# A change to a kernel

A Trainium2 kernel in raw Bass. Each change is traced through the code before it is run; then its result is given, and at the end why.

## The inputs

From the reference program:

~~~python
D_MODEL = 1024
BATCH = 1
SEQ = 512
DEPTH = 1
DEC_BATCH = 8
DEC_SEQ = 1
PAST_LEN = 4096
PAGE_SIZE = 128
D_A = D_MODEL
H_A = 8
DK_A = D_A // H_A
DV_A = D_A // H_A
D_B = D_MODEL
P_B = 64
H_B = D_B // P_B
N_STATE = 128
G_B = 2
CONV_W = 4
D_CONV_A = 2 * D_A
D_CONV_B = D_B + 2 * G_B * N_STATE
D_MIX = D_A + D_B
SPLIT_SIZES = (D_A, D_A, D_A, D_A, H_A, H_A, D_B, D_CONV_B, H_B)
D_PROJ = sum(SPLIT_SIZES)
CHUNK = 128
PEER_HEADS = 8
N_KEYS = 128
N_EXPERTS = N_KEYS * N_KEYS
D_KEY = 256
PEER_TOPK = 16
PEER_BLOCK = 256
EPS = 1e-6
kernel_name = 'hymba_mlstm_ssd_peer_step'
~~~

The reference program's inputs, by name, type and shape:

~~~text
x_prompt: float32 [1, 512, 1024]
x_sample: float32 [8, 1, 1024]
c_prompt: float32 [1, 1024]
c_sample: float32 [8, 1024]
state_mlstm_c: float32 [1, 8, 8, 128, 128]
state_mlstm_n: float32 [1, 8, 8, 128]
state_mlstm_m: float32 [1, 8, 8]
state_mlstm_conv: float32 [1, 8, 3, 2048]
state_ssm: float32 [1, 8, 16, 64, 128]
state_ssm_conv: float32 [1, 8, 3, 1536]
w_ada: float32 [1, 1024, 6144]
b_ada: float32 [1, 6144]
norm1_g: float32 [1, 1024]
norm2_g: float32 [1, 1024]
w_in: float32 [1, 1024, 6688]
mlstm_gate_b: float32 [1, 2, 8]
conv_a_w: float32 [1, 4, 2048]
conv_a_b: float32 [1, 2048]
mlstm_norm_g: float32 [1, 1024]
conv_b_w: float32 [1, 4, 1536]
conv_b_b: float32 [1, 1536]
dt_bias: float32 [1, 16]
a_log: float32 [1, 16]
d_skip: float32 [1, 16]
ssm_norm_g: float32 [1, 1024]
w_out: float32 [1, 2048, 1024]
peer_w_query: float32 [1, 1024, 2048]
peer_sub_keys: float32 [1, 2, 128, 128]
peer_u: float32 [1, 16384, 1024]
peer_v: float32 [1, 16384, 1024]
final_norm_g: float32 [1024]
~~~

## The kernel

This version passes the check below. Parts that the changes do not touch are left out, as marked.

~~~python
from contextlib import ExitStack
import concourse.bass as bass
from concourse import mybir
F32 = mybir.dt.float32
F32R = mybir.dt.float32r
BF16 = mybir.dt.bfloat16
U32 = mybir.dt.uint32
ALU = mybir.AluOpType
ACT = mybir.ActivationFunctionType
AX_X = mybir.AxisListType.X
P = 128
D = 1024
KD = D // P
T = 512
B = 8
N = T + B
HN = N // 2
L = 128
NC = T // L
H_A = 8
# ... lines 21 to 24 left out
NQ, NK, NV, NO, NZ, NX = 0, 8, 16, 24, 32, 40
# ... lines 26 to 39 left out
        self.engine, self.sem, self.n = engine, sem, 0
# ... lines 41 to 49 left out
    def sem(self, name):
        self.semaphores.append(self.nc.alloc_semaphore(name=name))
        return self.semaphores[-1]
# ... lines 53 to 56 left out
class Area:
    def __init__(self, nc, ctx, name, size):
        self.nc, self.name, self.views = nc, name, 0
        self.offset = -(-nc.sbuf_base // 32) * 32
        ctx.enter_context(nc.sbuf_tensor(name, [P, size], F32))
def carve(area, at, shape, dt=F32):
# ... lines 63 to 69 left out
class Modulation:
    GROUPS = 4
    def __init__(self, nc, S, cols):
        self.nc, self.S, self.cols = nc, S, cols
    def multiply(self, row_bank, w):
        per = KD // self.GROUPS
# ... lines 76 to 85 left out
        at = slice(first, first + n)
# ... lines 87 to 92 left out
        sem = ctx.sem
        self.nc, self.A, self.S, self.XH, self.XL, self.x_dram = nc, A, S, XH, XL, x_dram
# ... lines 95 to 100 left out
        self.hT = S.proj[:, SLOTS - KD:SLOTS, :]
        self.sums = pairs[1]
        self.ps = [banks[2], banks[3], pairs[0][:, 0, :], banks[0], banks[1], pairs[0][:, 1, :], pairs[1][:, 0, :], pairs[1][:, 1, :]]
# ... lines 104 to 136 left out
        A = self.A
        for tile, at, src in self.loads:
# ... lines 139 to 141 left out
        wv = A["w_ada"][0].rearrange("(k p) n -> p k n", p=P)
# ... lines 143 to 145 left out
        A, S = self.A, self.S
# ... lines 147 to 150 left out
        for at, col, n in ((0, IG0, 8), (32, IG0 + 8, 8), (64, DT0, 16)):
            sp.dma_start(S.wg[:, :, at:at + n], wi[:, :, col:col + n]).then_inc(self.small_in, 16)
        for row, src in enumerate((A["mlstm_gate_b"][0, 0], A["mlstm_gate_b"][0, 1])):
# ... lines 154 to 158 left out
        nc, S = self.nc, self.S
        own = Chain(pool, self.pool_own)
# ... lines 161 to 166 left out
        own(nc.gpsimd.affine_select(out=S.far[:, :], in_=S.far[:, :], compare_op=ALU.is_ge, fill=FAR,
                                    base=0, pattern=[[1, P]], channel_multiplier=-1))
    def vector(self, dve, own):
        nc, S, ps, V = self.nc, self.S, self.ps, self.nc.vector
# ... lines 171 to 219 left out
        nc, S, A = self.nc, self.S, self.nc.scalar.activation
# ... lines 221 to 227 left out
        own = Chain(act, self.act_own)
# ... lines 229 to 237 left out
        S, A = self.S, self.nc.scalar.activation
# ... lines 239 to 251 left out
        nc, S, ps = self.nc, self.S, self.ps
# ... lines 253 to 292 left out
        sem = ctx.sem
        self.nc, self.S, self.R, self.O, self.at = nc, S, R, O, 0
# ... lines 295 to 298 left out
        R.a, R.M = row(H_A), row(H_A)
        R.cum, R.dt = row(H_B), row(H_B)
# ... lines 301 to 314 left out
        self.acted, self.zeroed, self.rowed, self.columned, self.expanded, self.spread, self.act_own, self.pool_own, self.out_done = (
            sem(n + "_gate") for n in ("acted", "zeroed", "rowed", "columned", "expanded", "spread", "act_own", "pool_own", "out_done"))
# ... lines 317 to 321 left out
        own = Chain(pool, self.pool_own)
        own(self.nc.gpsimd.memset(self.pick, 0.0))
        for at in (0, 32):
# ... lines 325 to 328 left out
        nc, S, R = self.nc, self.S, self.R
# ... lines 330 to 341 left out
        nc, S, R = self.nc, self.S, self.R
        A = nc.scalar.activation
# ... lines 344 to 365 left out
        S, R, v = self.S, self.R, self.nc.vector
# ... lines 367 to 438 left out
        sem = ctx.sem
        self.nc, self.S, self.R, self.O, self.z_in = nc, S, R, O, z_in
# ... lines 441 to 451 left out
        self.X = [view((P, NC, L)) for _ in range(2)]
        self.E = [view((P, NC, L)) for _ in range(2)]
        self.so = view((P, 2, P))
        self.a, self.cb, self.py, self.px = banks
        self.m = {n: sem(n + "_ssd") for n in ("bc_in", "bc_out", "x_in", "x_out", "spread", "xs", "exps", "weighed", "y_in", "y_out", "inter_in", "state", "inter_out",
                                                "t_in", "t_out", "so_in", "so_ready", "o_done")}
        self.tok = lambda slot, c: S.proj[:, slot, c * L:(c + 1) * L]
    def tensor(self, pe, s, k):
        nc, S, m, HG = self.nc, self.S, self.m, self.HG
        tok, g = self.tok, s // 2
# ... lines 462 to 534 left out
        S, m, V, HG = self.S, self.m, self.nc.vector, self.HG
# ... lines 536 to 567 left out
        S, m = self.S, self.m
# ... lines 569 to 591 left out
        S, m, V, HG = self.S, self.m, self.nc.vector, self.HG
# ... lines 593 to 609 left out
def front_phase(nc, A, S, R, O, XH, XL, x_dram):
    per = 2
    cols = per * P
    wv = A["w_in"][0].rearrange("(k p) n -> p k n", p=P)
# ... lines 614 to 625 left out
    before = lambda n, act: sum(1 for i in range(n) if on_act[i] == act)
# ... lines 627 to 631 left out
    with Phase(nc) as ctx:
        sb = lambda n, s, d=F32: ctx.enter_context(nc.sbuf_tensor(f"{n}_in", s, d))
        wb = [sb(f"wb{i}", [P, KD, cols]) for i in range(2)]
        wH = [sb(f"wH{i}", [P, KD, P], F32R) for i in range(2)]
        wL = [sb(f"wL{i}", [P, KD, P], F32R) for i in range(2)]
        y = sb("y", [P, 2, T])
        ps = [ctx.enter_context(nc.psum_tensor(f"ps{i}_in", [P, 2, 512], F32)) for i in range(2)]
        banks = [ctx.enter_context(nc.psum_tensor(f"bank{i}_in", [P, 512], F32)) for i in range(4)]
        w_in = [ctx.sem(f"w_in{i}_in") for i in range(2)]
        high, low, product, by_act, by_dve, own_s, convd, used = (ctx.sem(f"{n}_in") for n in ("high", "low", "product", "by_act", "by_dve", "dve_own", "convd", "used"))
        X = Ssd(nc, S, R, O, ctx, 0, banks, by_act)
# ... lines 643 to 671 left out
        def _(act):
            own = Chain(act, G.act_own)
            def move_high(n):
                if n % per == 0:
                    act.wait_ge(w_in[n // per % 2], 16 * (n // (2 * per) + 1))
                if n >= 2:
                    act.wait_ge(product, n - 1)
                nc.scalar.activation(wH[n % 2][:, :, :], wb[n // per % 2][:, :, n % per * P:(n % per + 1) * P], ACT.Identity).then_inc(high, 1)
# ... lines 680 to 740 left out
        def _(pe):
            B0.tensor(pe)
            pe.wait_ge(low, 1)
            for k in range(KD):
                pe.wait_ge(B0.x_low, k + 1)
                for h in range(2):
                    tok = slice(h * HN, (h + 1) * HN)
# ... lines 748 to 754 left out
            for n in range(1, len(chunks)):
# ... lines 756 to 758 left out
                for h in range(2):
                    tok = slice(h * HN, (h + 1) * HN)
# ... lines 761 to 777 left out
        def _(dve):
            V = nc.vector
            own = Chain(dve, own_s)
            def conv(n, slot, raw, taps, stride, bias):
# ... lines 782 to 791 left out
                for j in (2, 1, 0):
                    d = 3 - j
                    last = V.scalar_tensor_tensor(out=yc[:, d:T], in0=x[:, 0:T - d], scalar=tap(j), in1=yc[:, d:T], op0=ALU.mult, op1=ALU.add)
# ... lines 795 to 816 left out
def mlstm_phase(nc, A, S, R, O):
    with Phase(nc) as ctx:
        sem = ctx.sem
# ... lines 820 to 823 left out
        kw = [sb(f"kw{i}", [P, NC, P]) for i in range(2)]
        X = [sb(f"x_ml{i}", [P, NC, L]) for i in range(2)]
        E = [sb(f"e_ml{i}", [P, NC, L]) for i in range(2)]
        C = sb("c_ml", [P, H_A, V1])
        ti = [sb(f"ti_ml{i}", [P, V1]) for i in range(2)]
        sq = [sb(f"sq_ml{i}", [P, NC, P]) for i in range(2)]
        den, r, mean, var = (sb(f"{n}_ml", [P, NC, H_A]) for n in ("den", "r", "mean", "var"))
        bank = lambda n: ctx.enter_context(nc.psum_tensor(n, [P, 512], F32))
        qk, st = ([bank(f"{n}{i}_ml") for i in range(2)] for n in ("qk", "st"))
# ... lines 833 to 838 left out
        tail_bank = [trk, trv, st[0], st[1]]
        wm_in = [sem(f"wm_in{i}_ml") for i in range(AHEAD)]
# ... lines 841 to 847 stand in the diff
        scored, turned, kv_ready, exps, xs, weighed, stepped, scaled_i, c_ready, num_ready = (
            sem(n + "_ml") for n in ("scored", "turned", "kv_ready", "exps", "xs", "weighed", "stepped", "scaled_i", "c_ready", "num_ready"))
        ones_set, squared, centred, var_ready, scored_var, rooted, factor, normed, hturned, hmoved, dve_own, act_own, n_out, o_done = (
            sem(n + "_ml") for n in ("ones_set", "squared", "centred", "var_ready", "scored_var", "rooted", "factor", "normed", "hturned", "hmoved", "dve_own", "act_own", "n_out", "out_done"))
        block = ctx.enter_context(nc.Block())
        q, k, v = (lambda h, c, s=s: S.proj[:, s + h, c * L:(c + 1) * L] for s in (NQ, NK, NV))
# ... lines 854 to 858 left out
        def _(pe):
            def prepare(h, part):
# ... lines 861 to 874 left out
                for c in range(NC):
                    src, to = (k, trk) if part == 2 else (v, trv)
# ... lines 877 to 938 left out
        def _(act):
            own = Chain(act, act_own)
            def keys_values(h):
# ... lines 942 to 945 left out
                for c in range(NC):
                    last = nc.scalar.activation(kw[h % 2][:, c, :], trk[:, c * L:(c + 1) * L], ACT.Copy, scale=col(c, 2, h))
# ... lines 948 to 956 left out
            def high(h):
                act.wait_ge(hmoved, h + 1)
                nc.scalar.activation(prompt(R.aH, h), S.proj[:, NQ + h, 0:T], ACT.Copy).then_inc(a_high, 1)
            def square(f):
                act.wait_ge(centred, f + 1)
                if f >= 2:
                    act.wait_ge(var_ready, f - 1)
                nc.scalar.activation(sq[f % 2][:, :, :], head(f), ACT.Square).then_inc(squared, 1)
            def root(g):
                act.wait_ge(scored_var, g + 1)
                own(nc.scalar.activation(pair(var, g), pair(var, g), ACT.Ln))
# ... lines 968 to 974 stand in the diff
            for h in range(H_A):
                if h + 1 < H_A:
                    keys_values(h + 1)
                g = h // 2 - 1
                for c in range(NC):
                    n = NC * h + c
                    if c:
# ... lines 982 to 984 left out
                        nc.scalar.activation(ti[n % 2][:, :], st[n % 2][:, 130:130 + V1], ACT.Copy, scale=col(c, 1, h)).then_inc(scaled_i, 1)
# ... lines 986 to 994 left out
                if h >= 6:
                    act.wait_ge(turned, H_A)
                    for k in range(4 * (h - 6), 4 * (h - 6) + 4):
                        nc.scalar.activation(prompt(R.zH, k), S.proj[:, NZ + k, 0:T], ACT.Copy).then_inc(z_high, 1)
# ... lines 999 to 1001 left out
            nc.scalar.activation(S.proj[:, 0:16, T:N], ys[:, 0:16, :], ACT.Silu)
# ... lines 1003 to 1017 stand in the diff
            v = nc.gpsimd
# ... lines 1019 to 1021 left out
            def low(h):
                pool.wait_ge(a_high, h + 1)
                v.tensor_tensor(prompt(R.aL, h), S.proj[:, NQ + h, 0:T], prompt(R.aH, h).bitcast(F32), ALU.subtract).then_inc(a_low, 1)
# ... lines 1025 to 1037 left out
            for k in range(4):
                pool.wait_ge(z_high, k + 1)
                v.tensor_tensor(prompt(R.zL, k), S.proj[:, NZ + k, 0:T], prompt(R.zH, k).bitcast(F32), ALU.subtract).then_inc(z_low, 1)
            scale(4)
            scale(5)
            for k in range(4, KD):
                pool.wait_ge(z_high, k + 1)
# ... lines 1045 to 1059 stand in the diff
            V = nc.vector
            for i in range(2):
                last = V.memset(va[i][:, :, P:V1], 1.0)
            last.then_inc(ones_set, 1)
            V.memset(row_bank, 0.0).then_inc(cleared, 1)
            def exponents(h):
# ... lines 1066 to 1068 left out
                for c in range(NC):
                    last = V.scalar_tensor_tensor(out=X[h % 2][:, c, :], in0=mb[:, c * L:(c + 1) * L], scalar=col(c, 0, h),
# ... lines 1071 to 1075 left out
            def denominators(g):
                dve.wait_ge(num_ready, NC * (2 * g + 2))
                last = num[:, :, 2 * g:2 * g + 2, P]
# ... lines 1079 to 1150 left out
        def _(sp):
            for key, old in (("conva", A["state_mlstm_conv"]), ("convb", A["state_ssm_conv"])):
                sp.dma_start(O["s_" + key][0, :, 0:2, :], old[0, :, 1:3, :]).then_inc(conv_out, 16)
# ... lines 1154 to 1157 left out
            for w, loaded in enumerate((w_first, w_second)):
                sp.wait_ge(m_product, MODS - 2 + 2 * w)
                sp.dma_start(R.raw[w], R.w_out_tile(w)).then_inc(loaded, 16)
            sp.wait_ge(c_ready, NC * H_A)
            sp.dma_start(O["p_c"][0, 0].rearrange("h d v -> d h v"), C[:, :, 0:P]).then_inc(o_done, 16)
            sp.wait_ge(n_out, 2)
# ... lines 1164 to 1172 stand in the diff
def out_phase(nc, A, S, R, O, x_dram):
    SQ, BUFS = 2, 4
# ... lines 1175 to 1186 stand in the diff
    T_YS = at_spread[2 * B - 1] + 1
    with Phase(nc) as ctx:
        sem = ctx.sem
# ... lines 1190 to 1195 stand in the diff
        vrow = sb("vrow", [SPLIT, D], F32R)
        brow = sb("brow", [SPLIT, 512], F32R)
        wk, qn, nd, hh, t1, t2 = (sb(f"{n}_sm", [P, B, H_A]) for n in ("wk", "qn", "nd", "hh", "t1", "t2"))
        dec, dt, yv, xd = (sb(f"{n}_sm", [P, KD, B]) for n in ("dec", "dt", "yv", "xd"))
        dsk = sb("dsk_sm", [P, KD])
# ... lines 1201 to 1205 left out
        po = [ctx.enter_context(nc.psum_tensor(f"po{i}_out", [P, 512], F32)) for i in range(2)]
        pv = [ctx.enter_context(nc.psum_tensor(f"pv{i}_sm", [P, 2, 512], F32)) for i in range(2)]
        pr = pv[1]
        ph = ctx.enter_context(nc.psum_tensor("ph_sm", [P, 512], F32))
        pm = ctx.enter_context(nc.psum_tensor("pm_sm", [P, 512], F32))
        m = {n: sem(n + "_sm") for n in ("zeroed", "highs", "gathered", "decayed", "in0", "in1", "in2", "in3", "turned", "rows", "spread", "updated", "read", "unit", "qn_in", "den_in", "num_in",
                                         "mean_in", "meant", "sq_in", "var_in", "var_out", "rooted", "n_in", "n_out", "o_done0", "o_done1", "o_done2", "o_done3", "o_done", "dve_own", "act_own")}
# ... lines 1213 to 1218 stand in the diff
        oc = O["s_c"][0].rearrange("b h d v -> d b h v")
        os_ = O["s_ssm"][0].rearrange("b (c a) p n -> (a p) b c n", a=2)
        wv = A["w_out"][0].rearrange("(k p) n -> p k n", p=P)
        x_sum, x_sq = S.proj[:, NX + 8, 0:T], [S.proj[:, NX + 9 + i, 0:T] for i in range(2)]
        at_evict = {8 * (n // 2) + 6 + 2 * (n % 2): n for n in range(KD)}
        units = [(a, b, SQ * u) for a, b in ((cv, oc), (sv, os_)) for u in range(NU)]
        sample_of = lambda k: S.proj[:, (NQ + k if k < KD else NZ + k - KD), T:N]
        @block.sync
        def _(sp):
# ... lines 1228 to 1237 stand in the diff
                if u >= BUFS:
                    sp.wait_ge(m[f"o_done{i}"], 16 * SQ)
                for b in range(SQ):
                    sp.dma_start(st[i][:, b], src[:, b0 + b]).then_inc(m[f"in{i}"], 16)
            for u in range(NU):
# ... lines 1243 to 1249 left out
                if t in LOAD_STATE:
                    load_state(LOAD_STATE[t])
# ... lines 1252 to 1259 stand in the diff
        def _(pool):
            def move_low(v):
                pool.wait_ge(e["high"], v - 1)
                blocked = lambda t: t.rearrange("p (a b) n -> p a b n", a=2)
                nc.gpsimd.tensor_tensor(wL[v % 2], blocked(raw[v // 2 % 2][:, :, v % 2 * P:(v % 2 + 1) * P]), wH[v % 2].bitcast(F32), ALU.subtract).then_inc(e["low"], 1)
            def decay(u):
                pool.wait_ge(m[f"in{u % BUFS}"], 16 * SQ * (u // BUFS + 1))
                if u == 0:
                    pool.wait_ge(e["homes"], 2)
                if u == NU:
                    pool.wait_ge(m["gathered"], 1)
                for b in range(SQ):
                    s = SQ * (u % NU) + b
                    factor = ba[:, :, 4 + s] if u < NU else dec[:, :, s]
                    last = nc.gpsimd.tensor_tensor(st[u % BUFS][:, b], st[u % BUFS][:, b], bcast(factor, 2, P), ALU.mult)
# ... lines 1275 to 1287 left out
        def _(pe):
# ... lines 1289 to 1333 left out
            for t in range(HALVES):
# ... lines 1335 to 1337 left out
                if t == T_DEN:
                    pe.wait_ge(m["qn_in"], 1)
                    nc.tensor.matmul(pm[:, 64:128], S.ones[:, :], flat(qn[:, :, :]), start=True, stop=True).then_inc(m["den_in"], 1)
                    nc.tensor.transpose(ph[0:64, 0:P], S.n0[:, :], S.ident[:, :]).then_inc(m["n_in"], 1)
# ... lines 1342 to 1347 left out
                if t == T_YS + 2:
                    pe.wait_ge(e["z_sq"], 1)
                    for k in range(KD):
                        mm = nc.tensor.matmul(pm[:, 256:256 + B], S.ones[:, :], xd[:, k, :], start=(k == 0), stop=(k == KD - 1))
# ... lines 1352 to 1362 stand in the diff
                    nc.tensor.matmul(po[0][:, :], S.ones[:, :], x_sum, start=True, stop=True).then_inc(e["x_sum"], 1)
            pe.wait_ge(e["s_rows"], 1)
# ... lines 1365 to 1368 left out
        def _(act):
            own = Chain(act, m["act_own"])
            copy = lambda out, x: nc.scalar.activation(out, x, ACT.Copy)
            def move_high(v):
                if v >= 4:
                    act.wait_ge(w_in[v // 2 % 2], 16 * (v // 4))
                act.wait_ge(e["product"], v - 1)
                copy(wH[v % 2], raw[v // 2 % 2][:, :, v % 2 * P:(v % 2 + 1) * P].rearrange("p (a b) n -> p a b n", a=2)).then_inc(e["high"], 1)
# ... lines 1377 to 1412 left out
        def _(dve):
# ... lines 1414 to 1416 left out
            perm = lambda t: t.rearrange("p h b -> p b h")
# ... lines 1418 to 1421 left out
            V.tensor_copy(ba[:, :, :], S.ba)
            own(V.tensor_copy(bb[:, :, :], S.bb))
            dve.sem_inc(e["homes"], 1)
            dve.wait_ge(m["highs"], 1)
            V.tensor_tensor(vrow[32:32 + B, :].rearrange("p (a n) -> p a n", a=2), pr[0:B, :, :],
                            vrow[0:B, :].bitcast(F32).rearrange("p (a n) -> p a n", a=2), ALU.subtract)
# ... lines 1428 to 1449 stand in the diff
                dve.wait_ge(m["spread"], s + 1)
                for h in range(H_A):
                    last = V.scalar_tensor_tensor(out=st[u][:, b, h, :], in0=pv[s % 2][:, h // 4, h % 4 * P:h % 4 * P + P], scalar=wk[:, s, h:h + 1],
                                                  in1=st[u][:, b, h, :], op0=ALU.mult, op1=ALU.add)
                last.then_inc(m["read"], 1)
                if b == SQ - 1:
                    dve.wait_ge(m["read"], s + 1)
                    dve.sem_inc(m["unit"], 1)
            def ssd(s):
                u, b = divmod(s, SQ)
                dve.wait_ge(m["decayed"], NU + u + 1)
                dve.wait_ge(m["spread"], B + s + 1)
                for c in range(KD):
                    g = c // 4
                    last = V.scalar_tensor_tensor(out=st[u][:, b, c, :], in0=pv[s % 2][:, 0, g * P:(g + 1) * P], scalar=xd[:, c, s:s + 1],
                                                  in1=st[u][:, b, c, :], op0=ALU.mult, op1=ALU.add)
                own(last)
                for c in range(KD):
                    g = c // 4
                    last = V.tensor_tensor_reduce(out=junk[:, c, :], in0=pv[s % 2][:, 0, 256 + g * P:256 + (g + 1) * P], in1=st[u][:, b, c, :],
# ... lines 1470 to 1480 left out
            for t in range(HALVES + 1):
                v = t // 2 - 1
                if t >= 2 and t % 2 == 0 and v // 2 % 2:
                    evict(2 * (v // 4) + v % 2)
# ... lines 1485 to 1490 stand in the diff
                    own(V.tensor_copy(flat(nd[:, :, :]), pm[:, 64:128]))
                    own(V.scalar_tensor_tensor(out=nd[:, :, :], in0=nd[:, :, :], scalar=-1.0, in1=nd[:, :, :], op0=ALU.mult, op1=ALU.max))
                    own(V.tensor_tensor(nd[:, :, :], nd[:, :, :], perm(ba[:, :, 20:28]), ALU.max))
# ... lines 1494 to 1525 left out
            own(V.tensor_tensor(xd[:, :, :], ph[:, 0:KD * B].rearrange("p (k b) -> p k b", b=B), S.mod[:, 16:16 + KD, 1:9], ALU.mult))
            V.tensor_tensor(S.xT[:, :, T:N], S.xT[:, :, T:N], xd[:, :, :], ALU.add)
NB = [TOPK // (a + 1) for a in range(TOPK)]
NCAND = sum(NB)
LOW = -3.0e38
TB = 32
NTB = T // TB
# ... lines 1533 to 1548 stand in the diff
        rs = sb("rs", [P, B])
        sq = sb("sq", [P, KD, B])
        ps = [ctx.enter_context(nc.psum_tensor(f"ps{i}_query", [P, 2, 512], F32)) for i in range(2)]
        pt = ctx.enter_context(nc.psum_tensor("pt_query", [P, 2, 512], F32))
        pm = ctx.enter_context(nc.psum_tensor("pm_query", [P, 512], F32))
        w_in = [sem(f"w_in{i}_query") for i in range(2)]
        q = {n: sem(n + "_query") for n in ("high", "low", "product", "evicted", "shuffled", "scaled_dve", "scaled_pool", "gains", "x_high", "shifted", "x_low", "s_sq", "s_sum", "s_scaled",
                                            "s_rooted", "s_shifted", "s_high", "s_low", "s_turned", "s_row", "s_out", "dve_own", "act_own")}
        block = ctx.enter_context(nc.Block())
        sample = hT[:, :, T:N]
# ... lines 1559 to 1566 stand in the diff
                    sp.wait_ge(q["s_row"], 1)
                    sp.dma_start(sample_rows, rows[:, :]).then_inc(q["s_out"], 16)
                    sp.wait_ge(q["x_low"], KD)
                    for dst, src in ((PH_, XH), (PL_, XL)):
                        for a in range(4):
                            for g in range(4):
                                sp.dma_start(dst[32 * a:32 * a + 32, g::4, :].bitcast(F32),
                                             src[32 * g:32 * g + 32, 2 * a:2 * a + 2, 0:T].bitcast(F32)).then_inc(q["shuffled"], 16)
            sp.wait_ge(q["shuffled"], 16 * 32)
            sp.wait_ge(q["s_out"], 16)
        @block.gpsimd
# ... lines 1578 to 1587 stand in the diff
        @block.scalar
        def _(act):
# ... lines 1590 to 1600 stand in the diff
                    act.wait_ge(q["scaled_pool"], BY_POOL.index(k) + 1)
# ... lines 1602 to 1609 stand in the diff
                    A_(rs[:, :], rs[:, :], ACT.Exp, scale=-0.5).then_inc(q["s_rooted"], 1)
                    move_high(1)
            act.wait_ge(q["s_shifted"], 1)
            A_(XH[:, :, T:N], sample, ACT.Copy).then_inc(q["s_high"], 1)
            for n in range(2, CHUNKS):
                move_high(n)
                if n == 3:
                    act.wait_ge(q["s_turned"], 1)
                    A_(halves(rows[:, :]), pt[0:B, :, :], ACT.Copy).then_inc(q["s_row"], 1)
        @block.tensor
        def _(pe):
            pe.wait_ge(q["s_sq"], 1)
# ... lines 1622 to 1640 stand in the diff
                        mm = nc.tensor.transpose(pt[0:B, k // 4, k % 4 * P:k % 4 * P + P], hT[:, k, T:N], S.ident[:, :])
                    mm.then_inc(q["s_turned"], 1)
        @block.vector
        def _(dve):
            own = Chain(dve, q["dve_own"])
            V = nc.vector
            V.tensor_tensor(sq[:, :, :], x_s, x_s, ALU.mult).then_inc(q["s_sq"], 1)
            for k in range(KD):
                if k not in BY_POOL:
                    V.tensor_tensor(hT[:, k, 0:T], S.xT[:, k, 0:T], S.rb[:, 0:T], ALU.mult).then_inc(q["scaled_dve"], 1)
# ... lines 1651 to 1665 left out
                V.tensor_tensor(XL[:, k, 0:T], hT[:, k, 0:T], XH[:, k, 0:T].bitcast(F32), ALU.subtract).then_inc(q["x_low"], 1)
# ... lines 1667 to 1672 left out
            V.tensor_tensor(XL[:, :, T:N], sample, XH[:, :, T:N].bitcast(F32), ALU.subtract).then_inc(q["s_low"], 1)
# ... lines 1674 to 1677 left out
class TopK:
    def __init__(self, nc, S, work, at, rows, H):
        self.nc, self.S, self.H, self.rows, self.end = nc, S, H, rows, at
        self.hit = self.part(work, H * TOPK, NCAND)
        self.wk = self.hit.rearrange("p a b -> p (a b)")[:, 0:2 * H * NKEY].rearrange("p (l k) -> p l k", k=NKEY)
# ... lines 1683 to 1698 left out
    def best_of(self, own, half, values, work, top, idx, lists):
        V = self.nc.vector
        at = slice(8 * half, 8 * half + 8)
        src = work if half else values
        for l in lists:
            last = V.max(top[:, l, at], src[:, l, :])
        own(last)
        for l in lists:
            last = V.max_index(idx[:, l, at], top[:, l, at], src[:, l, :])
            if not half:
                last = V.match_replace(work[:, l, :], top[:, l, at], src[:, l, :], LOW)
# ... lines 1710 to 1714 left out
        V, n, H = self.nc.vector, self.rows, self.H
# ... lines 1716 to 1736 left out
        at = self.half_of(part)
# ... lines 1738 to 1744 left out
        V = self.nc.vector
# ... lines 1746 to 1748 left out
        V = self.nc.vector
# ... lines 1750 to 1752 left out
    def numbers(self, own, part=None):
        at = self.half_of(part)
        own(self.nc.vector.reduce_sum(self.ei[:, at], self.hit[:, at, :], AX_X))
    def experts(self, own, row, column):
        V = self.nc.vector
# ... lines 1758 to 1762 left out
class Hidden:
    def __init__(self, nc, A, S, ctx, pa, hidden_dram):
        sb = lambda n, s, d=F32: ctx.enter_context(nc.sbuf_tensor(f"{n}_hid", s, d))
        self.nc, self.S, self.dram, self.pa = nc, S, hidden_dram, pa
# ... lines 1767 to 1774 left out
        self.turned, self.high, self.low, self.hidden, self.gelued = (ctx.sem(f"{n}_hid") for n in ("turned", "high", "low", "hidden", "gelued"))
# ... lines 1776 to 1788 left out
    def move_high(self, act, u):
        act.wait_ge(self.turned, u + 1)
        if u >= 2:
            act.wait_ge(self.hidden, u - 1)
        self.nc.scalar.activation(self.utH[:, u % 2], self.ut[:, u % 2], ACT.Copy).then_inc(self.high, 1)
# ... lines 1794 to 1815 left out
def quads_by_unit():
# ... lines 1817 to 1824 left out
    first = [sum(counts[:u]) for u in range(UNITS + 1)]
    assert first[UNITS] == T // 4 and extra >= 0
    return [range(first[u], first[u + 1]) for u in range(UNITS)]
def expert_phase(nc, A, S, O, qry, gates, hidden_dram, sample_rows):
# ... lines 1829 to 1835 left out
    with Phase(nc) as ctx:
        sem = ctx.sem
        banks = ctx.enter_context(nc.psum_tensor("bank", [P, 8, 512], F32))
        bank = [banks[:, i, :] for i in range(8)]
        quad = [b.rearrange("p (a n) -> p a n", n=P) for b in bank]
        H = Hidden(nc, A, S, ctx, bank[6:8], hidden_dram)
# ... lines 1842 to 1844 left out
        at = KS.end
# ... lines 1846 to 1852 left out
        us, xs = rows[0:2], rows[2:4]
# ... lines 1854 to 1860 left out
        sq = [carve(work, 13312 + 512 * i, (P, T)) for i in range(2)]
# ... lines 1862 to 1869 left out
        wH = [carve(sc, 4096, (P, JG, T), F32R), H.utH[:, :, :, :].rearrange("p a k n -> p (a k n)").rearrange("p (a b) -> p a b", b=T)]
        wL = [carve(sc, 6144, (P, JG, T), F32R), H.utL[:, :, :, :].rearrange("p a k n -> p (a k n)").rearrange("p (a b) -> p a b", b=T)]
        keys_in, keys_t, keys_s, gathered, scored, kept = (sem(n + "_sc") for n in ("keys_in", "keys_t", "keys_s", "gathered", "scored", "kept"))
# ... lines 1873 to 1876 left out
        v_high, v_low, weighted, w_high, w_low, mixed = (sem(n + "_v") for n in ("high", "low", "weighted", "w_high", "w_low", "mixed"))
# ... lines 1878 to 2349 left out
def program(nc, A, O, gates, hidden_dram):
    S, R = Buffers(), Buffers()
    with ExitStack() as whole:
# ... lines 2353 to 2355 left out
        S.ident = sb(whole, "ident", [P, P])
        S.ones = sb(whole, "ones", [P, P])
        S.iota = sb(whole, "iota", [P, P])
        S.vec = sb(whole, "vec", [P, NVEC])
        S.mod = sb(whole, "mod", [P, 48, 9])
        S.rb = sb(whole, "rb", [P, N])
# ... lines 2362 to 2367 stand in the diff
            S.wg = sb(mixers, "wg", [P, KD, 96])
            S.col = sb(mixers, "col", [H_B, 5])
# ... lines 2370 to 2382 left out
            with ExitStack() as ctx:
                hH = sb(ctx, "hH_in", [P, KD, N], F32R)
                hL = sb(ctx, "hL_in", [P, KD, N], F32R)
# ... lines 2386 to 2394 left out
            with ExitStack() as ctx:
                R.wstage = Area(nc, ctx, "wstage", 4096)
                R.raw = [carve(R.wstage, 2048 * i, (P, KD, 2 * P)) for i in range(2)]
                parts = carve(S.projarea, NX * N, (P, 12, N), F32R)
                quads = lambda at: parts[:, at:at + 2, 0:T].rearrange("p a (b n) -> p a b n", n=P)
# ... lines 2400 to 2405 stand in the diff
        sample_rows = nc.dram_tensor("sample_rows_dram", (B, D), F32, kind="Internal").ap()
        with ExitStack() as experts:
            S.sel = sb(experts, "sel", [P, 3, N])
            S.pH = sb(experts, "pH", [P, KD, T], F32R)
            S.pL = sb(experts, "pL", [P, KD, T], F32R)
            S.area = Area(nc, experts, "area", NC * 16 * NKEY)
            S.sc = carve(S.area, 0, (P, NC, 16, NKEY))
            S.scS = sb(experts, "scS", [PH * B, 2, NKEY])
            S.work = Area(nc, experts, "work", WORK)
            qry = carve(S.work, 0, (P, 16, N))
            with ExitStack() as ctx:
# ... lines 2417 to 2423 stand in the diff
        "mlstm_norm_g", "conv_b_w", "conv_b_b", "dt_bias", "a_log", "d_skip", "ssm_norm_g", "w_out", "peer_w_query",
        "peer_sub_keys", "peer_u", "peer_v", "final_norm_g"]
# ... lines 2426 to 2448 left out
~~~

## The check

Each version is built for the chip and then run in the instruction-level simulator with its race detector on. The run must end, and the outputs must be finite and agree with the reference within bounds. A version can fail by a data race, a semaphore race, a deadlock, NaN or inf, wrong values, a read of memory that it has not written, or a refusal by the build. The simulator fills memory that was never written with NaN and refuses most reads of bytes that still belong to an earlier tile.

## Change 1, to the kernel above

~~~diff
--- before.py
+++ after.py
@@ -841,7 +841,7 @@
         cleared, m_product, mrows_out, mturned = (sem(n + "_ml") for n in ("cleared", "m_product", "mrows_out", "mturned"))
         wa = A["w_ada"][0].rearrange("(k p) n -> p k n", p=P)
         ys, yt = sb("ys_conv", [P, 28, B]), sb("yt_conv", [P, 28, B])
-        tail = lambda g, n: S.proj[0:11, NX + g:NX + g + n, 0:512]
+        tail = [t[0:11].rearrange("p c n -> p (c n)") for t in (X[0], X[1], E[0], E[1], kw[0], kw[1], sq[0])]
         conv_own, sampled, z_high, a_high, z_low, a_low, tailed, rowed, conv_out, w_first, w_second, w_high = (
             sem(n + "_ml") for n in ("conv_own", "sampled", "z_high", "a_high", "z_low", "a_low", "tailed", "rowed", "conv_out", "w_first", "w_second", "w_high"))
         prompt = lambda t, k: t[:, k, 0:T]
@@ -968,7 +968,9 @@
                 nc.scalar.activation(pair(var, g), pair(var, g), ACT.Exp, scale=-0.5).then_inc(rooted, 1)
             def tail_row(g):
                 act.wait_ge(tailed, g + 1)
-                nc.scalar.activation(tail(g, 1)[:, 0, :], tail_bank[g % 4][0:11, :], ACT.Copy).then_inc(rowed, 1)
+                if g == 6:
+                    act.wait_ge(var_ready, H_A)
+                nc.scalar.activation(tail[g], tail_bank[g % 4][0:11, :], ACT.Copy).then_inc(rowed, 1)
             act.wait_ge(ones_set, 1)
             keys_values(0)
             exponentials(0)
@@ -1003,15 +1005,14 @@
             nc.scalar.activation(S.proj[:, NX:NX + 12, T:N], ys[:, 16:28, :], ACT.Silu).then_inc(sampled, 1)
             high(4)
             high(5)
+            act.wait_ge(w_first, 16)
+            for v in range(2):
+                nc.scalar.activation(R.wH[v], R.raw[0][:, :, v * P:(v + 1) * P].rearrange("p (a b) n -> p a b n", a=2), ACT.Copy).then_inc(w_high, 1)
             root(3)
             for g in range(7):
                 tail_row(g)
             high(6)
             high(7)
-            act.wait_ge(conv_out, 16 * 6)
-            act.wait_ge(w_first, 16)
-            for v in range(2):
-                nc.scalar.activation(R.wH[v], R.raw[0][:, :, v * P:(v + 1) * P].rearrange("p (a b) n -> p a b n", a=2), ACT.Copy).then_inc(w_high, 1)
         @block.gpsimd
         def _(pool):
             own = Chain(pool, conv_own)
@@ -1045,15 +1046,15 @@
                 v.tensor_tensor(prompt(R.zL, k), S.proj[:, NZ + k, 0:T], prompt(R.zH, k).bitcast(F32), ALU.subtract).then_inc(z_low, 1)
             low(2)
             low(3)
+            for u in range(2):
+                pool.wait_ge(w_high, u + 1)
+                v.tensor_tensor(R.wL[u], R.raw[0][:, :, u * P:(u + 1) * P].rearrange("p (a b) n -> p a b n", a=2), R.wH[u].bitcast(F32), ALU.subtract)
             scale(6)
             scale(7)
             pool.wait_ge(sampled, 2)
             v.tensor_scalar(S.proj[:, NK:NK + 8, T:N], S.proj[:, NK:NK + 8, T:N], KSCALE, None, ALU.mult)
             for h in range(4, H_A):
                 low(h)
-            for u in range(2):
-                pool.wait_ge(w_high, u + 1)
-                v.tensor_tensor(R.wL[u], R.raw[0][:, :, u * P:(u + 1) * P].rearrange("p (a b) n -> p a b n", a=2), R.wH[u].bitcast(F32), ALU.subtract)
         @block.vector
         def _(dve):
             own = Chain(dve, dve_own)
@@ -1164,9 +1165,10 @@
             sp.dma_start(O["p_n"][0, 0], S.nrow).then_inc(o_done, 16)
             sp.wait_ge(rowed, 7)
             for key, n, at in (("conva", 4, 0), ("convb", 3, 4)):
-                sp.dma_start(O["p_" + key][0, 0].rearrange("j (g n) -> j g n", n=512), tail(at, n)[0:3]).then_inc(conv_out, 16)
-                sp.dma_start(O["s_" + key][0, :, 2, :].rearrange("b (g n) -> b g n", n=512), tail(at, n)[3:11]).then_inc(conv_out, 16)
-            sp.wait_ge(conv_out, 16 * 6)
+                for g in range(n):
+                    sp.dma_start(O["p_" + key][0, 0, :, g * 512:(g + 1) * 512], tail[at + g][0:3]).then_inc(conv_out, 16)
+                    sp.dma_start(O["s_" + key][0, :, 2, g * 512:(g + 1) * 512], tail[at + g][3:11]).then_inc(conv_out, 16)
+            sp.wait_ge(conv_out, 16 * 16)
             sp.wait_ge(o_done, 32)
             sp.wait_ge(w_first, 16)
             sp.wait_ge(w_second, 16)
@@ -1175,12 +1177,12 @@
     NU = B // SQ
     HALVES, UNITS_OUT = 32, 16
     SPREAD = {1 + s: s for s in range(B)}
-    SPREAD.update({10 + 7 * j // 5: B + j for j in range(B)})
+    SPREAD.update({12 + 7 * j // 5: B + j for j in range(B)})
     at_spread = {s: t for t, s in SPREAD.items()}
     NUMERATOR = {4 + 2 * u: u for u in range(NU)}
     STORE = {5 + 2 * u: u for u in range(NU)}
     STORE.update({at_spread[B + SQ * u + SQ - 1] + 1: NU + u for u in range(NU)})
-    DECAY = {max(at_spread[SQ * u] - 4, -1 - (u == 0)): u for u in range(2 * NU)}
+    DECAY = {max(at_spread[SQ * u] - (4 if u < NU else 2), -1 - (u == 0)): u for u in range(2 * NU)}
     LOAD_STATE = {7 + 2 * u: NU + u for u in range(NU)}
     LOAD_W = {4 * w - 7: w for w in range(3, 10)}
     T_DEN, T_MEAN, T_VAR, T_HEADS = 11, 14, 17, 19
@@ -1190,6 +1192,8 @@
         sb = lambda n, s, d=F32: ctx.enter_context(nc.sbuf_tensor(n, s, d))
         raw, wH, wL = R.raw, R.wH, R.wL
         wide = [carve(R.wstage, 2048 * i, (P, 2, D)) for i in range(2)]
+        tile_of = lambda w: st[w - 10][:, :, :, :].rearrange("p b h n -> p b (h n)") if 10 <= w < 14 else wide[w % 2]
+        lane = lambda w: (w - 8) % 4
         ba, bb = sb("ba_out", [P, H_A, 28]), sb("bb_out", [P, H_B, 21])
         pick = sb("pick_out", [SPLIT, H_B], F32R)
         st = [sb(f"state{i}", [P, SQ, 8, P]) for i in range(BUFS)]
@@ -1213,6 +1217,7 @@
         e = {n: sem(n + "_out") for n in ("high", "low", "product", "evicted", "homes", "x_in", "z_sq", "z_sum", "z_scaled", "z_rooted", "samples", "s_product", "s_rows", "s_turned",
                                           "squared", "added", "x_sum", "x_scaled")}
         w_in = [sem(f"w_in{i}_out") for i in range(2)]
+        wide_in = [sem(f"wide_in{i}_out") for i in range(4)]
         block = ctx.enter_context(nc.Block())
         cv = A["state_mlstm_c"][0].rearrange("b h d v -> d b h v")
         sv = A["state_ssm"][0].rearrange("b (c a) p n -> (a p) b c n", a=2)
@@ -1228,10 +1233,14 @@
             def load_w(w):
                 if 3 <= w < 10:
                     sp.wait_ge(e["low"], 2 * (w - 2))
-                if w >= 10:
-                    sp.wait_ge(e["s_product"], w - 9)
-                tile, src = (raw[w % 2], R.w_out_tile(w)) if w < 8 else (wide[w % 2], wv[:, 2 * (w - 8):2 * (w - 7), :])
-                sp.dma_start(tile, src).then_inc(w_in[w % 2], 16)
+                if 10 <= w < 14:
+                    sp.wait_ge(m[f"o_done{w - 10}"], 2 * 16 * SQ)
+                if w >= 14:
+                    sp.wait_ge(e["s_product"], w - 13)
+                if w < 8:
+                    sp.dma_start(raw[w % 2], R.w_out_tile(w)).then_inc(w_in[w % 2], 16)
+                else:
+                    sp.dma_start(tile_of(w), wv[:, 2 * (w - 8):2 * (w - 7), :]).then_inc(wide_in[lane(w)], 16)
             def load_state(u):
                 src, _, b0 = units[u]
                 i = u % BUFS
@@ -1252,8 +1261,9 @@
             for w in range(10, 16):
                 load_w(w)
             sp.wait_ge(m["n_out"], 1)
+            sp.dma_start(R.wq, R.wq_src).then_inc(m["o_done"], 16)
             sp.dma_start(O["s_n"][0].rearrange("b h d -> (b h) d"), nrow[:, :]).then_inc(m["o_done"], 16)
-            sp.wait_ge(m["o_done"], 16)
+            sp.wait_ge(m["o_done"], 32)
             for i in range(BUFS):
                 sp.wait_ge(m[f"o_done{i}"], 2 * 16 * SQ)
         @block.gpsimd
@@ -1352,11 +1362,11 @@
                     mm.then_inc(e["z_sum"], 1)
             pe.wait_ge(e["samples"], 1)
             for w in range(8, 16):
-                pe.wait_ge(w_in[w % 2], 16 * (w // 2))
+                pe.wait_ge(wide_in[lane(w)], 16 * ((w - 8) // 4 + 1))
                 for i in range(2):
                     k = 2 * (w - 8) + i
                     for c in range(2):
-                        mm = nc.tensor.matmul(pv[0][0:B, c, :], sample_of(k), wide[w % 2][:, i, c * 512:(c + 1) * 512], start=(k == 0), stop=(k == 2 * KD - 1))
+                        mm = nc.tensor.matmul(pv[0][0:B, c, :], sample_of(k), tile_of(w)[:, i, c * 512:(c + 1) * 512], start=(k == 0), stop=(k == 2 * KD - 1))
                 mm.then_inc(e["s_product"], 1)
                 if w == 10:
                     pe.wait_ge(e["added"], KD - 1)
@@ -1428,22 +1438,24 @@
             V.tensor_tensor(brow[32:32 + B, :], ph[0:B, :], brow[0:B, :].bitcast(F32), ALU.subtract).then_inc(m["rows"], 1)
             kT, qT = (perm(S.proj[:, s:s + 8, T:N]) for s in (NK, NQ))
             own(V.tensor_tensor(wk[:, :, :], kT, perm(ba[:, :, 12:20]), ALU.mult))
-            n0 = S.n0[:, :].rearrange("p (b h) -> p b h", b=B)
-            own(V.tensor_tensor(n0, n0, perm(ba[:, :, 4:12]), ALU.mult))
-            own(V.tensor_tensor(n0, n0, wk[:, :, :], ALU.add))
-            V.tensor_tensor(qn[:, :, :], n0, qT, ALU.mult).then_inc(m["qn_in"], 1)
-            for a in range(2):
-                ps = slice(64 * a, 64 * a + 64)
-                V.tensor_copy(dec[ps], bb[ps, a::2, 4:12])
-                V.tensor_copy(dt[ps], bb[ps, a::2, 12:20])
-                last = V.tensor_copy(dsk[ps], bb[ps, a::2, 20])
-            last.then_inc(m["gathered"], 1)
             xs = S.proj[:, NX:NX + KD, T:N]
             zs = S.proj[:, NZ:NZ + KD, T:N]
             dve.wait_ge(m["rows"], 1)
-            dve.wait_ge(m["gathered"], 1)
-            own(V.memset(yv[:, :, :], 0.0))
-            own(V.tensor_tensor(xd[:, :, :], dt[:, :, :], xs, ALU.mult))
+            def gather():
+                for a in range(2):
+                    ps = slice(64 * a, 64 * a + 64)
+                    V.tensor_copy(dec[ps], bb[ps, a::2, 4:12])
+                    V.tensor_copy(dt[ps], bb[ps, a::2, 12:20])
+                    last = V.tensor_copy(dsk[ps], bb[ps, a::2, 20])
+                last.then_inc(m["gathered"], 1)
+            def norms():
+                n0 = S.n0[:, :].rearrange("p (b h) -> p b h", b=B)
+                own(V.tensor_tensor(n0, n0, perm(ba[:, :, 4:12]), ALU.mult))
+                own(V.tensor_tensor(n0, n0, wk[:, :, :], ALU.add))
+                V.tensor_tensor(qn[:, :, :], n0, qT, ALU.mult).then_inc(m["qn_in"], 1)
+                dve.wait_ge(m["gathered"], 1)
+                own(V.memset(yv[:, :, :], 0.0))
+                own(V.tensor_tensor(xd[:, :, :], dt[:, :, :], xs, ALU.mult))
             def heads(s):
                 u, b = divmod(s, SQ)
                 dve.wait_ge(m["decayed"], u + 1)
@@ -1485,6 +1497,10 @@
                 if t in SPREAD:
                     s = SPREAD[t]
                     (heads if s < B else ssd)(s % B)
+                if t == 3:
+                    gather()
+                if t == 8:
+                    norms()
                 if t == T_DEN + 1:
                     dve.wait_ge(m["den_in"], 1)
                     dve.wait_ge(m["num_in"], NU)
@@ -1533,16 +1549,17 @@
 JG = 4
 NG = NKEY // JG
 UNITS = NKEY
-def query_phase(nc, A, S, XH, XL, hT, qry, PH_, PL_, buffers, sample_rows):
+def query_phase(nc, A, S, XH, XL, hT, qry, PH_, PL_, buffers, sample_rows, first):
     per = 2
     cols = per * P
     CHUNKS = 2 * PH
     wv = A["peer_w_query"][0].rearrange("(k p) n -> p k n", p=P)
-    BY_POOL = (1, 3, 5, 6, 7)
+    BY_POOL = (2, 4, 5, 7)
     with Phase(nc) as ctx:
         sb = lambda n, s: ctx.enter_context(nc.sbuf_tensor(f"{n}_query", s, F32))
         sem = ctx.sem
         wb = [carve(buffers, 2048 * i, (P, KD, cols)) for i in range(2)]
+        raw = lambda n: (first if n < per else wb[n // per % 2])[:, :, n % per * P:(n % per + 1) * P]
         wH = [carve(buffers, 4096 + 1024 * i, (P, KD, P), F32R) for i in range(2)]
         wL = [carve(buffers, 6144 + 1024 * i, (P, KD, P), F32R) for i in range(2)]
         rows = sb("rows", [B, D])
@@ -1559,8 +1576,8 @@
         x_s = S.xT[:, :, T:N]
         @block.sync
         def _(sp):
-            for p in range(CHUNKS // per):
-                if p >= 2:
+            for p in range(1, CHUNKS // per):
+                if p >= 3:
                     sp.wait_ge(q["low"], per * (p - 1))
                 sp.dma_start(wb[p % 2], wv[:, :, p * cols:(p + 1) * cols]).then_inc(w_in[p % 2], 16)
                 if p == 3:
@@ -1578,10 +1595,10 @@
         def _(pool):
             def move_low(n):
                 pool.wait_ge(q["high"], n + 1)
-                nc.gpsimd.tensor_tensor(wL[n % 2], wb[n // per % 2][:, :, n % per * P:(n % per + 1) * P], wH[n % 2].bitcast(F32), ALU.subtract).then_inc(q["low"], 1)
+                nc.gpsimd.tensor_tensor(wL[n % 2], raw(n), wH[n % 2].bitcast(F32), ALU.subtract).then_inc(q["low"], 1)
             for k in BY_POOL:
                 nc.gpsimd.tensor_tensor(hT[:, k, 0:T], S.xT[:, k, 0:T], S.rb[:, 0:T], ALU.mult).then_inc(q["scaled_pool"], 1)
-                if k == BY_POOL[2]:
+                if k == BY_POOL[0]:
                     move_low(0)
             for n in range(1, CHUNKS):
                 move_low(n)
@@ -1590,11 +1607,13 @@
             own = Chain(act, q["act_own"])
             A_ = nc.scalar.activation
             def move_high(n):
-                if n % per == 0:
-                    act.wait_ge(w_in[n // per % 2], 16 * (n // (2 * per) + 1))
+                p = n // per
+                if p and n % per == 0:
+                    act.wait_ge(w_in[p % 2], 16 * ((p + 1) // 2))
                 if n >= 2:
                     act.wait_ge(q["product"], n - 1)
-                A_(wH[n % 2], wb[n // per % 2][:, :, n % per * P:(n % per + 1) * P], ACT.Copy).then_inc(q["high"], 1)
+                A_(wH[n % 2], raw(n), ACT.Copy).then_inc(q["high"], 1)
+            move_high(0)
             act.wait_ge(q["gains"], 1)
             for k in range(KD):
                 if k in BY_POOL:
@@ -1602,8 +1621,6 @@
                 else:
                     act.wait_ge(q["scaled_dve"], sum(1 for i in range(k + 1) if i not in BY_POOL))
                 A_(XH[:, k, 0:T], hT[:, k, 0:T], ACT.Identity, bias=S.mod[:, 24 + k, 0:1], scale=S.gs[:, k, 0:1]).then_inc(q["x_high"], 1)
-                if k == 2:
-                    move_high(0)
                 if k == 4:
                     act.wait_ge(q["s_scaled"], 1)
                     own(A_(rs[:, :], rs[:, :], ACT.Ln))
@@ -1622,19 +1639,21 @@
             for k in range(KD):
                 mm = nc.tensor.matmul(pm[:, 0:B], S.ones[:, :], sq[:, k, :], start=(k == 0), stop=(k == KD - 1))
             mm.then_inc(q["s_sum"], 1)
-            for n in range(CHUNKS):
-                pe.wait_ge(q["low"], n + 1)
-                if n >= 2:
+            for n, h in [(0, 0), (1, 0), (0, 1), (1, 1)] + [(n, h) for n in range(2, CHUNKS) for h in range(2)]:
+                if h == 0:
+                    pe.wait_ge(q["low"], n + 1)
+                if h == 0 and n >= 2:
                     pe.wait_ge(q["evicted"], n - 1)
-                for h in range(2):
-                    tok = slice(h * HN, (h + 1) * HN)
-                    if n == 0 and h == 1:
-                        pe.wait_ge(q["s_low"], 1)
-                    for k in range(KD):
-                        if n == 0 and h == 0:
-                            pe.wait_ge(q["x_low"], k + 1)
-                        for p, (a, b) in enumerate(((wH, XH), (wH, XL), (wL, XH))):
-                            mm = nc.tensor.matmul(ps[n % 2][:, h, 0:HN], a[n % 2][:, k, :], b[:, k, tok], start=(k == 0 and p == 0), stop=(k == KD - 1 and p == 2))
+                if n == 0 and h == 1:
+                    pe.wait_ge(q["s_low"], 1)
+                tok = slice(h * HN, (h + 1) * HN)
+                for k in range(KD):
+                    if n == 0 and h == 0:
+                        pe.wait_ge(q["x_low"], k + 1)
+                    for p, (a, b) in enumerate(((wH, XH), (wH, XL), (wL, XH))):
+                        mm = nc.tensor.matmul(ps[n % 2][:, h, 0:HN], a[n % 2][:, k, :], b[:, k, tok], start=(k == 0 and p == 0), stop=(k == KD - 1 and p == 2))
+                if h == 0:
+                    continue
                 mm.then_inc(q["product"], 1)
                 if n == 1:
                     for k in range(KD):
@@ -2362,6 +2381,8 @@
         S.gs = sb(whole, "gs", [P, KD, 9])
         S.xarea = Area(nc, whole, "xarea", KD * N)
         S.xT = carve(S.xarea, 0, (P, KD, N))
+        wq_at = -(-(nc.sbuf_base + 4 * KD * B) // 32) * 32
+        wq = nc.alloc_sbuf_tensor_at("wq_first", [P, KD, 2 * P], F32, offset=wq_at)[:, :, :]
         x_dram = nc.dram_tensor("x_spill_dram", (P, KD * N), F32, kind="Internal").ap()
         with ExitStack() as mixers:
             S.far = sb(mixers, "far", [P, P])
@@ -2400,6 +2421,7 @@
                 R.wH, R.wL = [quads(2 * i) for i in range(2)], [quads(4 + 2 * i) for i in range(2)]
                 w_out = A["w_out"][0].rearrange("(k p) n -> p k n", p=P)
                 R.w_out_tile = lambda w: w_out[:, KD * (w % 2):KD * (w % 2) + KD, 2 * P * (w // 2):2 * P * (w // 2 + 1)]
+                R.wq, R.wq_src = wq, A["peer_w_query"][0].rearrange("(k p) n -> p k n", p=P)[:, :, 0:2 * P]
                 mlstm_phase(nc, A, S, R, O)
                 out_phase(nc, A, S, R, O, x_dram)
         S.accs = sb(whole, "accs", [P, KD, B])
@@ -2417,7 +2439,7 @@
                 hH = sb(ctx, "hH", [P, KD, N], F32R)
                 hL = sb(ctx, "hL", [P, KD, N], F32R)
                 h2T = sb(ctx, "h2T", [P, KD, N])
-                query_phase(nc, A, S, hH, hL, h2T, qry, S.pH, S.pL, S.area, sample_rows)
+                query_phase(nc, A, S, hH, hL, h2T, qry, S.pH, S.pL, S.area, sample_rows, wq)
             expert_phase(nc, A, S, O, qry, gates, hidden_dram, sample_rows)
 _INS = ["x_prompt", "x_sample", "c_prompt", "c_sample", "state_mlstm_c", "state_mlstm_n", "state_mlstm_m", "state_mlstm_conv",
         "state_ssm", "state_ssm_conv", "w_ada", "b_ada", "norm1_g", "norm2_g", "w_in", "mlstm_gate_b", "conv_a_w", "conv_a_b",
~~~

### Trace

1. Hunks in order.
- mlstm: `tail` becomes a list of views of `X[0..1]`, `E[0..1]`, `kw[0..1]`, `sq[0]`; `tail_row` gains a wait on `var_ready`; ACT's `R.wH` copies and Pool's `R.wL` subtractions move earlier, and `conv_out` is no longer waited on by ACT; SP stores the tails in 14 DMAs.
- out phase: `SPREAD` and `DECAY` move; `tile_of`, `lane` and four semaphores `wide_in` are new; w=10..13 go into `st[0..3]`; an extra DMA loads `R.wq`; PE waits on `wide_in`; DVE work moves into `gather` and `norms`.
- query: the first weight pair comes from `first`; `BY_POOL`, the wait counts and the PE loop order change.
- program: `wq_first` is placed at a hand-computed offset.

2. Do the new tail views overwrite live data? Each view is 4*128 = 512 floats on partitions 0..10, which matches the 512-column bank. ACT reaches `tail_row(0)` after `root(3)`, which waits `scored_var` 4. That value follows the variances of all heads, hence the numerators that used X, E and kw. For `sq[0]`, `act.wait_ge(var_ready, H_A)` says all eight variance products are done. These overwrites are closed.

3. Are the store counts right? The old total was 2 state DMAs plus 4 = 6. Now it is 2 + 2*(4+3) = 16, and SP waits `16 * 16`. Each destination is [3,512] or [8,512], matching its view. SP waits `rowed` 7 first, so the data is written.

4. Was the removed ACT wait on `conv_out` needed? It kept `R.wH`, which lies in slots from NX, from overwriting tails that SP still read. The tails have left those slots. ACT still waits `w_first` 16 before reading `R.raw[0]`, and Pool waits `w_high` u+1 before its own read. Pool's wait precedes `scale(6)`, while ACT's copies precede `root(3)`, so Pool's wait needs nothing that Pool issues later in the printed lines. The PE lines that give `m_product` are left out.

5. Out-phase schedule by hand. `12 + 7*j//5` gives 12,13,14,16,17,19,20,21. Stores fall at 5,7,9,11 and 14,17,20,22; state loads at 7,9,11,13. `DECAY` keys are -2,-1,1,3 and 10,12,15,18. All keys within each table are distinct. `T_YS` is 22 and `T_YS + 2` is 24, below 32. `gather` at t=3 precedes Pool's `decay(4)` at t=10; `norms` at t=8 precedes PE's `T_DEN` of 11 and `ssd(0)` at 12. No value is taken before it is produced here.

6. Wide tiles, by w.
- w=8: `wide[0]`, lane 0.
- w=9: `wide[1]`, lane 1.
- w=10, 11: `st[0]`, `st[1]`, lanes 2, 3.
- w=12, 13: `st[2]`, `st[3]`, lanes 0, 1.
- w=14, 15: `wide[0]`, `wide[1]`, lanes 2, 3.
Data slots: w=14 waits `s_product` 1, so `wide[0]` has been consumed by w=8; w=15 waits 2, so `wide[1]` has been consumed by w=9. `st[w-10]` waits `o_done` of 64, both stores of that buffer. The view [P,2,1024] has the right size. The data slots are protected in these lines.

7. Are the semaphores protected as well? PE runs `pe.wait_ge(wide_in[lane(w)], 16 * ((w - 8) // 4 + 1))`: 16 for w=8..11 and 32 for w=12..15. Take lane 2. SP issues w=10, adding 16 to `wide_in[2]`, then 11, 12 and 13, then w=14 after `sp.wait_ge(e["s_product"], w - 13)`, i.e. 1. A value of 1 says that PE finished w=8. It says nothing about the arrival of w=10. So w=10 and w=14 can both be in flight on `wide_in[2]` while PE has its wait for 16 still open.

8. Can that wait be met by mixed increments? The Trainium skill (DMA: Bandwidth & Descriptors) states that a DMA's 16 comes as separate increments from engines that finish independently, and that two DMAs in flight on one semaphore can let a wait pass before the first has landed. With some of w=10's engines late, w=14's increments fill the count to 16, and PE reads `st[0]` before it is whole. Both being issued by SP is no cover, because completion is not FIFO per issuing engine.

9. Other lanes. Lane 3: w=15 waits `s_product` 2, which means w=9 consumed, not w=11. Lane 0: w=12 waits `o_done2` of 64 only. That is about stores and does not include w=8's arrival, and the printed SP lines hold no wait on `wide_in`. Lane 1, w=9 and w=13, is the same. The replaced code made w=10 wait `s_product` 1, which included PE's wait for w=8 on the same semaphore, so one DMA was open per semaphore. The new distance of four lanes needs `s_product` w-11 for w=12 and up, while the code offers w-13 or nothing. The order is missing in all four lanes.

10. Is `m["o_done"]` similar? The `wq` load and the `nrow` store share it, but its one wait is for 32, the full sum. It closes.

11. `wq_first` sits 256 bytes past the base (rounded up), leaving room for `accs`. Which mixer buffers would share its 8192 bytes stands partly in left-out lines. The later overlap with `S.pH`, if any, is ordered: the shuffles come after p=3's wait for `low` 4, after both chunks of `first` have been read.

12. Query. The w_in counts are p=1:16, p=2:16, p=3:32, p=4:32. p=3 waits `low` 4, so p=1's wait has been passed before its semaphore is reused; p=4 waits 6, covering p=2. PE order (0,0),(1,0),(0,1),(1,1): (1,0) needs `low` 2, whose `move_high(1)` needs no product; (0,1) waits `s_low`. The halves lie in separate banks, so each start flag clears only its own. `product` still counts once per n. No cycle appears.

13. Weighing: one fault is established, the reuse of each `wide_in` semaphore by a DMA not ordered after the PE wait for the earlier one. It is there on every schedule as a missing order, though wrong data would need unlucky timing. The placement of `wq_first` remains open but unproven. The forecast is a report of a semaphore race in the out phase.

Verdict before the run: it fails with a semaphore race (chance of passing: 7 in 100).

### Result

The version failed with a semaphore race.

~~~text
SemaphoreRace: PE (I-7094) waits for semaphore $152 wide_in0_out >= 16, which can be met by SP (I-6451) (incremented it to 16) and also by SP (I-6459) (incremented it to 32): on hardware the wait may pass after either.
~~~

## Trying a fix

Steps 7 to 9 found it: PE's wait for `wide_in0_out` >= 16 belongs to w=8, SP I-6451 is likely its load, and SP I-6459, reaching 32, likely w=12's. Each load from w=12 needs `s_product` w-11; one changed guard supplies that in all four lanes.

~~~diff
--- before.py
+++ after.py
@@ -1236,6 +1236,6 @@
                 if 10 <= w < 14:
                     sp.wait_ge(m[f"o_done{w - 10}"], 2 * 16 * SQ)
-                if w >= 14:
-                    sp.wait_ge(e["s_product"], w - 13)
+                if w >= 12:
+                    sp.wait_ge(e["s_product"], w - 11)
                 if w < 8:
                     sp.dma_start(raw[w % 2], R.w_out_tile(w)).then_inc(w_in[w % 2], 16)
~~~

SP now issues w=12..15 after `s_product` 1..4, hence after PE's waits for w=8..11 on the same lanes. These counts also cover the reuse of `wide[0]` and `wide[1]`. No cycle appears: w=8..11 are issued first, and the replaced code asked for the same counts or higher ones. The remaining risk is a fault that the first report hid, above all `wq_first`, some of whose neighbours stand in left-out lines. Chance of passing: 80 in 100.

The patched version passed the check.

The run confirms that the stricter `s_product` counts order each second load of a lane; a chip was not tried. The patch cures the fault. It gives up some overlap: w=12 and w=13 can no longer be issued before PE has finished w=8 and w=9, and w=14 and w=15 wait for w=10 and w=11. The other place to mend is the list `wide_in`, with one semaphore for each of the eight loads.

## Why change 1 failed

The rule is the check's own, in the message: a wait must not be satisfiable by an increment that is ordered neither after the wait nor after the increments that it counts. Before the change, loads alternated between two semaphores and `sp.wait_ge(e["s_product"], w - 9)` placed each load from w=10 after PE's wait for the load two before it.

A chip could be harmed: PE could read part of a wide tile before it lands. Such a loss was not run.

The trace in hindsight. The forecast was right. Steps 7 to 9 decided it: step 7 worked lane 2 (w=10 and w=14), and step 9 named lane 0 (w=8 and w=12), the pair the message reports, and gave the distance w-11 that the patch uses.

Step 2's link from the variances back to the users of `X`, `E` and `kw` rests on left-out lines. Step 11 left the placement of `wq_first` open. The patched version keeps both unchanged, so its pass settles them for the check only.

To carry over. When loads are spread over fewer semaphores than there are loads and the consumer waits for each load in turn, not only for the full sum, check that each reissue on a semaphore is ordered after the consumer's wait for the previous load on it, or after all the increments that this wait counts. A wait that frees the destination buffer need not give that order.
